# A change to a kernel

A Trainium2 kernel in raw Bass. Each change is traced through the code before it is run; then its result is given, and at the end why.

## The inputs

From the reference program:

~~~python
D_MODEL = 1024
BATCH = 1
SEQ = 512
DEPTH = 2
HEAD_DIM = 64
ROPE_THETA = 10000.0
EPS = 1e-6
N_MIXERS = 2
DIL_GROUPS = ((128, 1), (512, 4), (2048, 16))
N_DIL_GROUPS = len(DIL_GROUPS)
DIL_HEADS = D_MODEL // HEAD_DIM
DIL_WIDTH = DIL_HEADS * HEAD_DIM
DIL_IN = 3 * N_DIL_GROUPS * DIL_WIDTH + DIL_WIDTH
DIFF_HEADS = D_MODEL // HEAD_DIM // 2
DIFF_QK_DIM = HEAD_DIM
DIFF_V_DIM = 2 * HEAD_DIM
DIFF_WIDTH = DIFF_HEADS * DIFF_V_DIM
DIFF_QK_WIDTH = 2 * DIFF_HEADS * DIFF_QK_DIM
DIFF_IN = 2 * DIFF_QK_WIDTH + 2 * DIFF_WIDTH
Q_BLOCK = 128
N_DIL_LAYERS = (DEPTH + 1) // 2
N_DIFF_LAYERS = DEPTH // 2
DEPTH_2 = 1
CHUNK = 64
A_HEADS = 8
A_HEAD_DIM = 64
A_WIDTH = A_HEADS * A_HEAD_DIM
IDX_HEADS = 4
IDX_DIM = 64
TOPK_MAX = 256
REL_BUCKETS = 32
REL_MAX_DIST = 128
SSM_GROUPS = 16
SSM_GROUP_CH = 16
SSM_WIDTH = SSM_GROUPS * SSM_GROUP_CH
SSM_STATE = 64
DT_MIN = 0.001
DT_MAX = 0.1
MEM_TOKENS = 256
MEM_HEADS = 4
MEM_HEAD_DIM = 64
N_BRANCHES = 3
FFN_DIM = 2816
def setup_inputs(seed=0):
    out = dict(first_inputs(seed))
    for name, value in second_inputs(seed + 1).items():
        if name != "x":
            out[name + "_2"] = value
    return out
def setup_inputs(seed=0):
    import zlib
    import numpy as np
    out = dict(_drawn_inputs(seed))
    spreads = {}
    factors = {'diff_lambda_q2': 5.868,
     'diff_lambda_k2': 8.0,
     'ffn1_norm_2': 8.0,
     'mix_norm_2': 8.0,
     'a_q_gain_2': 8.0,
     'a_k_gain_2': 8.0,
     'rel_bias_2': 3.227,
     'ssm_lambda_re_2': 64.0,
     'ssm_lambda_im_2': 44.008,
     'ssm_log_dt_2': 48.264,
     'ssm_b_re_2': 62.32,
     'ssm_b_im_2': 62.656,
     'ssm_c_re_2': 63.424,
     'ssm_c_im_2': 62.68,
     'mem_norm_2': 8.0,
     'm_q_gain_2': 8.0,
     'm_k_gain_2': 8.0,
     'ffn2_norm_2': 22.655,
     'final_norm_2': 7.751,
     'diff_lambda_q1': 6.932,
     'diff_lambda_k1': 8.0}
    for name, (base, spread) in spreads.items():
        noise = np.random.default_rng([zlib.crc32(name.encode()), seed]).standard_normal(out[name].shape)
        drawn = base * np.exp(spread * noise) if base else spread * noise
        out[name] = __import__('jax').numpy.asarray(drawn.astype(out[name].dtype))
    for name, factor in factors.items():
        out[name] = (out[name] * factor).astype(out[name].dtype)
    return out
~~~

## The kernel

This version passes the check below. Parts that the changes do not touch are left out, as marked.

~~~python
import math
from collections import Counter, namedtuple
from contextlib import ExitStack
import numpy as np
import concourse.bass as bass
from concourse import mybir
P = 128
D = 1024
S = 512
NT = S // P
KC = D // P
KP = 2
PIECE = KP * 512
RAW = 4
SPLIT = 4
HD = 64
# ... lines 17 to 22 left out
ROW = HD + 2
# ... lines 24 to 28 left out
TOPK = min(256, S // 4)
# ... lines 30 to 37 left out
for _name, _n in (("ident", P), ("exchange", P), ("cos", S), ("sin", S), ("mask_first", 384), ("mask_band", 512),
                  ("mask_causal", 512), ("mask_16", P), ("mask_limit", P), ("onehot", 640)):
    CONSTS[_name] = (_at, _at + _n)
    _at += _n
N_CONSTS = _at
PARAMS = {}
_at = 0
for _name, _n in (("a_q_gain", 1), ("a_k_gain", 1), ("m_q_gain", 1), ("m_k_gain", 1),
                  ("lam_re", 8), ("lam_im", 8), ("log_dt", 8), ("ssm_d", 16), ("rel_bias", 8),
                  ("b_re", P), ("b_im", P), ("c_re", P), ("c_im", P), ("mem_gain", 8)):
    PARAMS[_name] = (_at, _at + _n)
    _at += _n
N_PARAMS = _at
ROWS = {}
_at = 0
for _name, _n in (("pre0", D), ("post0", D), ("pre1", D), ("post1", D), ("ffn1", D), ("mix", D), ("ffn2", D),
                  ("final", D), ("subln", P), ("lq1", HD), ("lk1", HD), ("lq2", HD), ("lk2", HD)):
    ROWS[_name] = (_at, _at + _n)
    _at += _n
N_ROWS = _at
FH = 12
ARENA = 22792
CH = 8
NCH = S // CH
GC = 16
KEPT = 2 * MEM + 2 * MEM
WIDE_AT = 6144
# ... lines 65 to 71 stand in the diff
Job = namedtuple("Job", "kind at n use")
Panel = namedtuple("Panel", "kind at n w cols K form src use needs base late")
Step = namedtuple("Step", "panel pieces k0 last end ahead look_at")
Piece = namedtuple("Piece", "w k0 kq c0 n parted split step halves landed home prior")
class Plan:
    def __init__(self):
        self.jobs, self.panels, self.steps, self.pieces = [], [], [], []
        self.count = Counter()
        self.bank = [0] * 8
        self.use_of = {}
        self.n_split, self.n_step = 0, 0
        self.n_ring, self.last_of = 0, [None] * SPLIT
        self.slot_landed = [0] * RAW
        self.parts = ((), (), (), ())
        self.hidden = 0
    def fill(self, b):
        self.bank[b] += 1
        return self.bank[b]
    def job(self, kind, *at, banks=()):
        n = self.count[kind]
        self.count[kind] += 1
        use = tuple(self.fill(b) for b in banks)
        self.use_of[kind, n] = use
        self.jobs.append(Job(kind, at, n, use))
        return use
    def piece(self, w, k0, kq, c0, n, parted, halves, wide, step=None):
        slot = len(self.pieces) % RAW
        self.slot_landed[slot] += 16 * halves
        home, prior = None, None
# ... lines 101 to 107 left out
        self.pieces.append(Piece(w, k0, kq, c0, n, parted, self.n_split, step, halves, self.slot_landed[slot], home, prior))
        self.n_split += 1 if parted else 0
        return len(self.pieces) - 1
    def panel(self, kind, w, c0, cols, form, at=(), K=KC, src="x", k_first=0, halves=1, after=(), base=0, late=((),) * 4,
              wide=(), look=(2, 2, 2), look_at=(0, 0, 0), order=None, needs=None, ready=None, per=2):
# ... lines 113 to 115 left out
        use = tuple(self.fill(base + b) for b in range(4))
# ... lines 117 to 143 left out
    def tile_parts(self, kind, n, b=None):
        b = 4 + 2 * (n % 2) if b is None else b
        use = self.job(kind, n, b, banks=(b, b + 1))
# ... lines 147 to 194 left out
    def tile(n):
        plan.job("norm_make", n)
        plan.tile_parts("norm_tile", n)
# ... lines 198 to 283 left out
    at = len(plan.panels) - 1
# ... lines 285 to 314 left out
    return behind
def gate_panels(plan, w, c0, layer):
    for c in range(2):
        yield from plan.panel("gate", w, c0 + c * 512, 512, "tile", at=(layer, c))
def dilated_layer(plan, begun):
    w = "dil_w_in"
    def projections(u):
        g, hf = u // 2, u % 2
        c = g * D + hf * 512
        if u == 0:
            yield from begun
        elif g < 2:
            yield from plan.panel("v", w, 6 * D + c, 512, "group" if g else "tile", at=(u,))
        yield from plan.panel("rope", w, c, 512, "feature", at=("q", u))
        yield from plan.panel("rope", w, 3 * D + c, 512, "feature", at=("k", u))
        plan.job("rope_end")
        if g < 2:
            return
        turns = []
        for m, _ in enumerate(plan.panel("vt", w, 6 * D + c, 512, "feature", at=(u,))):
            if m >= 4:
                turns.append(m - 4)
            while len(turns) > 1:
                plan.job("v_turn", u, turns.pop(0), banks=(6,))
            yield
# ... lines 340 to 350 stand in the diff
                    plan.job("d_score", u, p, 0, banks=(4, 5))
# ... lines 352 to 377 stand in the diff
        plan.job("d_store", u)
    def memory_squares():
        for n in range(2):
            plan.job("mem_in", n)
            for _ in range(4):
                yield
            plan.job("mem_norm", n)
            yield
    side = memory_squares()
    for u in range(6):
        interleave(projections(u), side, UNIT_RATIO)
        side = attention(u)
    def first_heads():
        plan.job("mix_load")
        for m in range(FIRST_HEADS):
            if m % 2 == 0 and m < 8:
                plan.job("mem_weigh", m // 2)
            yield
        plan.job("mix_ratio", 0)
        plan.job("mix_weight", 0)
    interleave(gate_panels(plan, w, 9 * D, 0), chain(side, first_heads()), GATE_RATIO)
    plan.job("mix_scale", 0)
    plan.job("row", "post0")
    plan.job("gain", "pre1")
    needs = [(), (), (), ()]
# ... lines 403 to 430 left out
        use = tuple(plan.fill(b) for b in (2, 3)) if first == 0 else use
# ... lines 432 to 443 left out
def differential_layer(plan):
# ... lines 445 to 451 left out
    def attention(u):
        jobs = [(hh, i) for hh in range(4) for i in range(NT)]
# ... lines 454 to 456 left out
        for n in range(N + 4):
# ... lines 458 to 464 left out
            if n >= 4:
                hh, i = jobs[n - 4]
                plan.job("f_values", u, hh, i, banks=(7,) if i == 0 else ())
                if i == NT - 1 and 4 * u + hh < 7:
                    plan.job("o_square", 4 * u + hh)
                if i == 0 and hh:
                    plan.job("o_mean", 4 * u + hh - 1)
# ... lines 472 to 494 left out
    plan.parts = (ready[0] + ready[1],) * NT
# ... lines 496 to 518 left out
    plan.parts = ((), (), (), ())
# ... lines 520 to 526 left out
def feed_forward(plan, w_in, w_out, side=iter(()), begun=None):
# ... lines 528 to 673 left out
        after = (("drained5", plan.use_of["m_back", NT - 1][0]),)
# ... lines 675 to 694 left out
    after = (("drained5", plan.use_of["s_back", NT - 1][0]),)
# ... lines 696 to 700 left out
    plan.parts = merged[1]
    return plan.panel("w_out", "w_out", 512, 512, "tile", at=(1,), wide=(0, 1, 2, 3), look=(6, 4), order=BY_TILE)
def make_plan():
    plan = Plan()
# ... lines 705 to 716 left out
    at = len(plan.panels) - 1
# ... lines 718 to 731 left out
def program(nc, I, out):
    ctx = ExitStack()
    with ctx:
# ... lines 735 to 747 left out
        xh = sb("xh", [P, KC, S], F32R)
        xl = sb("xl", [P, KC, S], F32R)
# ... lines 750 to 752 left out
        with nc.sbuf_tensor("hidden_hi", [P, FH, S], F32R) as hidden_hi, nc.sbuf_tensor("hidden_lo", [P, FH, S], F32R) as hidden_lo:
# ... lines 754 to 756 left out
        arena = sb("arena", [P, ARENA])
        bank = [ctx.enter_context(nc.psum_tensor(f"bank{i}", [P, 512], F32)) for i in range(8)]
        scratch = nc.dram_tensor("scratch_heads", (3, S, DIL_HEADS * ROW), F32, kind="Internal").ap()
        scratch_bias = nc.dram_tensor("scratch_bias", (8, 640), F32, kind="Internal").ap()
        scratch_gates = nc.dram_tensor("scratch_gates", (24, P, S), F32, kind="Internal").ap()
        scratch_table = nc.dram_tensor("scratch_table", (8, P, S), F32, kind="Internal").ap()
        scratch_mem = nc.dram_tensor("scratch_mem", (2, P, 512), F32, kind="Internal").ap()
        scratch_u = nc.dram_tensor("scratch_u", (S, 256), F32, kind="Internal").ap()
        plan = make_plan()
        jobs, panels, steps, pieces, use_of = plan.jobs, plan.panels, plan.steps, plan.pieces, plan.use_of
        filled = [sem(f"filled{b}") for b in range(8)]
        drained = [sem(f"drained{b}") for b in range(8)]
# ... lines 769 to 778 left out
        def carve(at, *shape):
            n = int(np.prod(shape))
            a = arena[:, at[0]:at[0] + n]
            at[0] += n
            assert at[0] <= ARENA, at[0]
            if len(shape) == 1:
                return a
            if len(shape) == 2:
                return a.rearrange("p (a b) -> p a b", a=shape[0])
            if len(shape) == 3:
                return a.rearrange("p (a b c) -> p a b c", a=shape[0], b=shape[1])
            return a.rearrange("p (a b c d) -> p a b c d", a=shape[0], b=shape[1], c=shape[2])
        def const(name, rows=P):
            a, b = CONSTS[name]
            return consts[0:rows, a:b]
        def param(name, i=None):
            a, b = PARAMS[name]
            return params[:, a:b] if i is None else params[:, a + i:a + i + 1]
        def tile(a, i):
            return a[:, i * P:(i + 1) * P]
        ident = const("ident")
        norm_ss, norm_rstd = small[:, 0:8], small[:, 8:16]
        square_tmp = arena[:, SQUARES_AT:SQUARES_AT + D]
        norm_tmp = arena[:, ARENA - KEPT - 2 * D:ARENA - KEPT].rearrange("p (a b) -> p a b", a=2)
        at = [0]
        QT, KT, VV = carve(at, 2, 4, S), carve(at, 2, 4, S), carve(at, 2, NT, 512)
        rope_a, rope_b = carve(at, 2, S), carve(at, 2, S)
# ... lines 806 to 811 stand in the diff
        at = [2 * 2 * 4 * S]
        heads = carve(at, NT, 3, DIL_HEADS * ROW)
        mins, corr, dens = [[small[:, a + b:a + c] for a in (16, 256)] for b, c in ((0, 16), (16, 64), (64, 112))]
        wide_split = [(wide_ring[:, i, 0, :], wide_ring[:, i, 1, :]) for i in range(5)]
        wide_split.append([a[:, FC - FH:FH, :].rearrange("p a b -> p (a b)") for a in (hidden_hi, hidden_lo)])
        at = [0]
        Y, y_tmp = carve(at, NT, D), carve(at, 512)
        row = arena[:, ARENA - KEPT:]
        late_ss = small[:, 248:252]
        at = [after_rope]
        E, f_pt, O, rowv = carve(at, 2, 2, S), carve(at, 2, S), carve(at, NT, D), carve(at, 4 * HD)
        o_sq, subln, o_rms = arena[:, ARENA - KEPT:ARENA - KEPT + 512], small[:, 211:212], small[:, 16:48]
        d_scores = [d_scores[:, 0, :], d_scores[:, 1, :], gain_row[:, 0:896]]
        E = [E[:, 0], E[:, 1], gain_row.rearrange("p (a b) -> p a b", a=2)]
        f_stat, neg_lam, lam2, inv_den = small[:, 256:268], small[:, 208:209], small[:, 209:211], small[:, 216:224]
        at = [2 * FH * S]
        ff_e, ff_hid = carve(at, 2, S), carve(at, 2, S)
        after_ff = at[0]
        kept = arena[:, ARENA - KEPT:ARENA]
        mkT = kept[:, 0:2 * MEM].rearrange("p (a b) -> p a b", a=2)
        mv = kept[:, 2 * MEM:KEPT].rearrange("p (a b) -> p a b", a=2)
        mem_kv, mem_tmp = carve(at, 2, 512), carve(at, D)
        memT = KT[:, 1].rearrange("p a (b n) -> p (a b) n", n=MEM)
        mem_out = KT[:, 1, 0:2, :]
        mem_rstd = [small[:, 240 + 2 * n:241 + 2 * n] for n in range(2)]
# ... lines 837 to 839 left out
        at = [after_ff + 2304]
        MT = carve(at, 16, P)
        table_tmp = carve(at, 2, 512)
# ... lines 843 to 853 left out
        at = [0]
        merged = carve(at, KC, S)
        qaT, qmT, U, gate_temp, kaT = carve(at, 4, S), carve(at, 2, S), carve(at, 16, NCH), carve(at, 2, S), carve(at, S)
        VK, o_tok = carve(at, NT, HD), carve(at, 512)
        choose = carve(at, 2048)
        h_work = [a.rearrange("p (h n) -> p h n", h=2) for a in (choose[:, 1024:2048], gain_row)]
        kdup = choose[:, 0:1024].rearrange("p (a b c) -> p a b c", a=NT, b=2)
        proj_k = carve(at, NT, 388)
        tiles_at, at_kept = at[0] - NT * 388, at[0]
        assert at[0] <= after_ff
        at = [0]
        qiT, proj_q, kiT = carve(at, 2, S), carve(at, NT, 512), carve(at, S)
        assert at[0] <= KC * S
        proj_qm = gate_temp.rearrange("p a (b c) -> p (a b) c", b=2)
        yT = U.rearrange("p (h a) b -> p h (a b)", h=2)
        at = [after_ff]
        at[0] += 1280
        z2 = carve(at, 2, S)
        at = [after_ff + 2304]
        h_pt = carve(at, 2, 2, S)
        uc_flat, X = carve(at, 2048), carve(at, 2, 8, NCH)
# ... lines 875 to 880 left out
        tanhs = [arena[:, a:a + S] for a in [tanh_at + S * i for i in range(6)] + [tiles_at, tiles_at + S]]
# ... lines 882 to 970 left out
        def tensor_program(T):
            def empty(b, use):
                if use > 1:
                    T.wait_ge(drained[b], use - 1)
            def mac(s, b, half=None):
# ... lines 976 to 979 left out
                cols = slice(0, S) if half is None else slice(half * 2 * P, (half + 1) * 2 * P)
                if st.k0 == 0:
                    empty(pb, p.use[b])
# ... lines 983 to 1018 left out
            def turn_tile(job, src):
                for c in range(2):
                    b = job.at[1] + c
                    empty(b, job.use[c])
                    for k in range(4):
                        ins = T.transpose(tile(bank[b], k), tile(src, 4 * c + k), ident)
                    ins.then_inc(filled[b], 1)
            def d_score(job, u, p, half):
                g, buf = u // 2, u % 2
                if p == 0 and half == 0:
                    T.wait_ge(roped, 8 * (u + 1))
                q, k = [[a[64 * c:64 * c + 64, buf, p, :] for c in range(2)] for a in (QT, KT)]
                spans = spans_of[min(g, 1)]
                tiles_ = range(NT) if g else (2 * half, 2 * half + 1)
                for c in range(2):
                    empty(4 + c, job.use[c])
                for i in tiles_:
                    a, n = spans[i]
                    a -= spans[tiles_[0]][0]
                    k0 = i * P if g else max(0, i - 1) * P
                    for c in range(2):
                        ins = T.matmul(bank[4 + c][:, a:a + n], tile(q[c], i), k[c][:, k0:k0 + n], start=True, stop=True)
                        if i == tiles_[-1]:
                            ins.then_inc(filled[4 + c], 1)
            def d_turn(job, u, hh):
                T.wait_ge(d_exped, job.n + 1)
                empty(6, job.use[0])
                for blk in range(4):
                    ins = T.transpose(tile(bank[6], blk), tile(d_scores[(8 * u + hh) % 3], blk), ident)
                ins.then_inc(filled[6], 1)
            def d_rest(job, u, hh):
                empty(6, job.use[0])
# ... lines 1051 to 1065 stand in the diff
                empty(6, job.use[0])
                for i in range(NT):
                    ins = T.transpose(tile(bank[6], i), tile(rope_a[:, j % 2, :], i), ident)
                ins.then_inc(filled[6], 1)
            def f_score(job, u, hh, i):
                buf, nk = u % 2, (i + 1) * P
                T.wait_ge(roped, 48 + 8 * (u + 1))
                for c in range(2):
                    off = 64 * c
                    empty(4 + c, job.use[c])
                    T.matmul(bank[4 + c][:, 0:nk], tile(QT[off:off + 64, buf, hh, :], i), KT[off:off + 64, buf, hh, 0:nk],
                             start=True, stop=True).then_inc(filled[4 + c], 1)
            def f_turn(job, u, hh, i):
                T.wait_ge(f_combined, job.n + 1)
                empty(6, job.use[0])
                for k in range(i + 1):
                    ins = T.transpose(tile(bank[6], k), tile(E[job.n % 3][:, 0, :], k), ident)
                ins.then_inc(filled[6], 1)
            def f_values(job, u, hh, i):
                buf, s = u % 2, job.n % 2
                T.wait_ge(drained[6], use_of["f_turn", job.n][0])
                if hh == 0 and i == 0:
                    T.wait_ge(drained[3], value_use[6 + u][3])
                if i == 0:
                    empty(7, job.use[0])
                for k in range(i + 1):
                    ins = T.matmul(tile(bank[7], i), tile(f_pt[:, s, :], k), VV[:, buf, k, hh * P:(hh + 1) * P], start=(k == 0), stop=(k == i))
                if i == NT - 1:
                    ins.then_inc(filled[7], 1)
            def mem_kv_mac(s, use):
# ... lines 1096 to 1098 left out
                if st.k0 == 0:
                    T.wait_ge(mem_weighed, KC)
                    for n in range(2):
                        empty(2 + n, use[n])
# ... lines 1103 to 1111 left out
            def mem_keys(job, n):
                T.wait_ge(mem_keyed, n + 1)
                empty(6, job.use[0])
                for j in range(2):
                    ins = T.transpose(tile(bank[6], j), tile(mem_kv[:, n, :], j), ident)
                ins.then_inc(filled[6], 1)
            def bias_table(job):
                for m, (lo, hi) in enumerate(((0, 512), (512, 640))):
                    empty(4 + m, job.use[m])
# ... lines 1121 to 1124 left out
            def k_make(job, f):
                if f == 0:
                    T.wait_ge(tables_made, 1)
                for g2 in range(2):
                    b, rows = 4 + g2, slice(64 * g2, 64 * g2 + 64)
                    empty(b, job.use[g2])
# ... lines 1131 to 1135 left out
            def p_turn(job, f):
                b = 4 + f % 2
                empty(b, job.use[0])
                for i in range(4):
                    ins = T.transpose(tile(bank[b], i), W_state[:, i % 2, 2 * f + i // 2, :], ident)
                ins.then_inc(filled[b], 1)
            def turn_chunks(b, use, sources_):
                empty(b, use)
                for n in range(NT):
                    ins = T.transpose(tile(bank[b], n), sources_(n), ident)
                ins.then_inc(filled[b], 1)
            def bias_head(job, h):
                T.wait_ge(hank_landed[h % 2], 16 * (h // 2 + 1))
                empty(6, job.use[0])
                T.matmul(bank[6][:, :], const("exchange"), hank[:, h % 2, :], start=True, stop=True).then_inc(filled[6], 1)
            def m_score(job, i):
# ... lines 1152 to 1154 left out
                for c in range(2):
                    empty(5 + c, job.use[c])
# ... lines 1157 to 1162 left out
            def m_turn(job, i):
                T.wait_ge(drained[6], use_of["m_score", i][1])
                for kb, tb in enumerate((7, 4)):
                    empty(tb, job.use[kb])
                    for n in range(4):
                        ins = T.transpose(tile(bank[tb], n), m_work[:, i % 2, n, kb * P:(kb + 1) * P], ident)
                    ins.then_inc(filled[tb], 1)
            def m_values(job, i):
                T.wait_ge(drained[7], use_of["m_turn", i][0])
                T.wait_ge(drained[4], use_of["m_turn", i][1])
                empty(7, job.use[0])
                for n in range(4):
                    h = 2 * (n % 2) + n // 2
                    for kb in range(2):
                        ins = T.matmul(bank[7][:, h * HD:(h + 1) * HD], tile(h_pt[:, i % 2, kb, :], n), mv[:, kb, h * HD:(h + 1) * HD],
                                       start=(kb == 0), stop=(kb == 1))
                ins.then_inc(filled[7], 1)
            def m_back(job, i):
                T.wait_ge(drained[7], use_of["m_values", i][0])
                empty(5, job.use[0])
                for j in range(2):
                    ins = T.transpose(tile(bank[5], j), tile(o_mem[:, i % 2, :], j), ident)
                ins.then_inc(filled[5], 1)
            def i_score(job, b, j):
# ... lines 1187 to 1191 left out
                for c in range(2):
                    empty(5 + c, job.use[c])
# ... lines 1194 to 1196 left out
            def s_score(job, b, j):
# ... lines 1198 to 1201 left out
                for c in range(2):
                    empty(5 + c, job.use[c])
# ... lines 1204 to 1213 left out
            def s_turn(job, b, j):
                T.wait_ge(s_exped, job.n + 1)
                for c in range(2):
                    tb = 7 - c
                    empty(tb, job.use[c])
                    for k in range(b + 1):
                        ins = T.transpose(tile(bank[tb], k), tile(h_work[job.n % 2][:, c, :], k), ident)
                    ins.then_inc(filled[tb], 1)
            def s_values(job, b, j):
                for c in range(2):
                    T.wait_ge(drained[7 - c], use_of["s_turn", job.n][c])
                if j == 0:
                    empty(4, job.use[0])
                for c in range(2):
                    h = 2 * j + c
                    for k in range(b + 1):
                        ins = T.matmul(bank[4][:, h * HD:(h + 1) * HD], tile(h_pt[:, job.n % 2, c, :], k), VK[:, k, :], start=(k == 0), stop=(k == b))
                if j == 3:
                    ins.then_inc(filled[4], 1)
            def s_back(job, b):
                T.wait_ge(drained[4], use_of["s_values", 4 * b][0])
                empty(5, job.use[0])
                for j in range(4):
                    ins = T.transpose(tile(bank[5], j), tile(o_tok, j), ident)
                ins.then_inc(filled[5], 1)
            def ss_turn(job, r):
                T.wait_ge(u_ordered, 2 * r + 2)
                empty(4 + r, job.use[0])
                for i in range(8):
                    g = 8 * r + i
                    ins = T.transpose(bank[4 + r][:, i * NCH:(i + 1) * NCH], u_by_group[:, g * P:(g + 1) * P], const("ident", NCH)[:, 0:NCH])
                ins.then_inc(filled[4 + r], 1)
            def ss_in(job, comp):
# ... lines 1247 to 1249 left out
                empty(4, job.use[0])
# ... lines 1251 to 1254 left out
            def ss_out(job, f):
# ... lines 1256 to 1259 left out
                for h, b in enumerate((4, 7)):
                    empty(b, job.use[h])
# ... lines 1262 to 1271 left out
            def ss_back(job, half):
# ... lines 1273 to 1275 left out
                empty(4, job.use[0])
                for s in range(CH):
                    ins = T.transpose(bank[4][:, s * NCH:(s + 1) * NCH], UC[:, s, half * P:(half + 1) * P], const("ident", NCH)[:, 0:NCH])
                ins.then_inc(filled[4], 1)
            for job in jobs:
# ... lines 1281 to 1286 left out
                    mac(*a)
                elif kind == "norm_tile":
                    T.wait_ge(normed, job.n + 1)
                    turn_tile(job, norm_tmp[:, a[0] % 2, :])
                elif kind == "warm":
                    n, b, count = a
                    for c in range(2):
                        empty(b + c, plan.use_of["mix", n][c])
                    for _ in range(count):
                        T.matmul(bank[b][:, :], ident, const("cos"), start=True, stop=True)
                elif kind == "mix":
                    T.wait_ge(mixed, job.n + 1)
                    turn_tile(job, mix[:, a[0] % 2, :])
                elif kind == "o_turn":
                    h = a[0]
                    T.wait_ge(o_weighed, h + 1)
                    empty(4 + h % 4, job.use[0])
                    for n in range(NT):
                        ins = T.transpose(tile(bank[4 + h % 4], n), tile(O[:, n, :], h), ident)
                    ins.then_inc(filled[4 + h % 4], 1)
                elif kind == "d_score":
                    d_score(job, *a)
                elif kind == "d_turn":
                    d_turn(job, *a)
                elif kind == "d_rest":
# ... lines 1312 to 1317 stand in the diff
                    f_score(job, *a)
                elif kind == "f_turn":
                    f_turn(job, *a)
                elif kind == "f_values":
                    f_values(job, *a)
                elif kind == "mem_kv":
                    mem_kv_mac(*a)
                elif kind == "mem_keys":
                    mem_keys(job, *a)
                elif kind == "bias_table":
                    bias_table(job)
                elif kind == "k_make":
                    k_make(job, *a)
                elif kind == "p_turn":
                    p_turn(job, *a)
                elif kind == "qm_turn":
                    T.wait_ge(qm_normed, 1)
                    turn_chunks(6 + a[0], job.use[0], lambda n: proj_qm[:, n, a[0] * P:(a[0] + 1) * P])
                elif kind == "k_turn":
                    T.wait_ge(k_normed, 1)
                    turn_chunks(5, job.use[0], lambda n: kdup[:, n, 1, :])
                    turn_chunks(6, job.use[1], lambda n: kdup[:, n, 0, :])
                elif kind == "qi_turn":
                    turn_chunks(6 + a[0], job.use[0], lambda n: proj_k[:, n, 64 + a[0] * P:64 + (a[0] + 1) * P])
                elif kind == "q_turn":
# ... lines 1343 to 1372 left out
        def vector_program(V):
# ... lines 1374 to 1391 left out
            def consume(p, o):
                psum = bank[o][:, 0:S if p.form == "feature" else p.cols]
# ... lines 1394 to 1483 left out
            def d_score(job, u, p, half):
                g, st = u // 2, stage[:, u % 2]
                if p == 0 and half == 0 and u >= 2:
                    V.wait_ge(stored[u % 2], 16 * (u // 2))
                for c in range(2):
                    hh, b = 2 * p + c, 4 + c
                    sc = d_scores[(8 * u + hh) % 3]
                    V.wait_ge(filled[b], job.use[c])
                    if g == 0:
                        base, n = ((0, 384), (384, 512))[half]
                        V.scalar_tensor_tensor(sc[:, base:base + n], bank[b][:, 0:n], HD ** -0.5, const("mask_band" if half else "mask_first"),
                                               ALU.mult, ALU.add).then_inc(drained[b], 1)
                        if half:
                            V.wait_ge(drained[b], job.use[c])
                            V.tensor_reduce(st[:, 0:1, hh, ROW - 1], sc[:, 0:P], AX.X, ALU.max, negate=True)
                            V.tensor_reduce(st[:, 1:4, hh, ROW - 1], sc[:, P:896].rearrange("p (a b) -> p a b", a=3),
                                            AX.X, ALU.max, negate=True).then_inc(d_scored, 1)
                    else:
                        m = const("mask_causal")[:, 384:512] if g == 1 else const("mask_16")
                        V.scalar_tensor_tensor(sc[:, 0:512].rearrange("p (a b) -> p a b", a=NT), bank[b][:, :].rearrange("p (a b) -> p a b", a=NT),
                                               HD ** -0.5, m.unsqueeze(1).to_broadcast([P, NT, P]), ALU.mult, ALU.add).then_inc(drained[b], 1)
                        V.wait_ge(drained[b], job.use[c])
                        V.tensor_reduce(st[:, :, hh, ROW - 1], sc[:, 0:512].rearrange("p (a b) -> p a b", a=NT), AX.X, ALU.max,
# ... lines 1507 to 1530 left out
            def mix_scale(n):
                H, b = heads_of(n), n % 2
                V.wait_ge(weights_made, n + 1)
                for g, k in ((0, DIL_HEADS), (1, ACT_HEADS)) if n else ((0, DIL_HEADS), (1, DIL_HEADS), (2, DIL_HEADS)):
                    w = corr[b][:, g * 16:g * 16 + k].unsqueeze(2).to_broadcast([P, k, HD])
                    V.tensor_tensor(H[:, g, 0:k, 0:HD], H[:, g, 0:k, 0:HD], w, ALU.mult).then_inc(heads_scaled, 1)
            def mix_sum(n):
# ... lines 1538 to 1544 left out
                V.tensor_tensor(m, H[:, 0, :, 0:HD], H[:, 1, :, 0:HD], ALU.add).then_inc(v_step, own.up())
                V.wait_ge(v_step, own.n)
                V.tensor_tensor(m, m, H[:, 2, :, 0:HD], ALU.add).then_inc(heads_mixed, 1)
# ... lines 1548 to 1551 left out
            def lambda_():
                V.wait_ge(row_landed, 48)
                for m in range(2):
                    a = 2 * m * HD
                    V.tensor_tensor(rowv[:, a:a + HD], rowv[:, a:a + HD], rowv[:, a + HD:a + 2 * HD], ALU.mult).then_inc(v_step, own.up())
                    V.wait_ge(v_step, own.n)
                    ins = V.tensor_reduce(lam2[:, m:m + 1], rowv[:, a:a + HD], AX.X, ALU.add)
# ... lines 1559 to 1565 left out
            def f_score(job, u, hh, i):
                s, nk = job.n % 3, (i + 1) * P
                for c in range(2):
                    V.wait_ge(filled[4 + c], job.use[c])
                    V.scalar_tensor_tensor(E[s][:, c, 0:nk], bank[4 + c][:, 0:nk], HD ** -0.5, const("mask_causal")[:, 384 - i * P:512],
# ... lines 1571 to 1573 left out
            def f_combine(job, u, hh, i):
                s, nk = job.n % 3, (i + 1) * P
                den = f_stat[:, 4 * s + 2:4 * s + 4]
                keep_den = inv_den[:, 4 * (hh % 2) + i:4 * (hh % 2) + i + 1]
# ... lines 1578 to 1584 left out
            def f_values(job, u, hh, i):
                if i == NT - 1:
                    h = 4 * u + hh
                    inv = inv_den[:, 4 * (hh % 2):4 * (hh % 2) + 4].unsqueeze(2).to_broadcast([P, NT, P])
# ... lines 1589 to 1604 left out
            def head_means(a, stat, tmp):
# ... lines 1606 to 1609 left out
                V.tensor_scalar(stat, stat, 1.0 / HD, EPS, ALU.mult, ALU.add).then_inc(head_meaned, heads_meaned.up())
                return heads_meaned.n
            def head_scale(a, stat, n, made_):
                V.wait_ge(head_rstd_made, n)
                V.tensor_tensor(a, a, stat.unsqueeze(2).to_broadcast([P, stat.shape[-1], HD]), ALU.mult).then_inc(made_, 1)
            def norm_heads(a, stat, tmp, made_):
                head_scale(a, stat, head_means(a, stat, tmp), made_)
            def by_head(a):
                return a.rearrange("p (h d) -> p h d", d=HD)
# ... lines 1619 to 1714 left out
            def k_place():
# ... lines 1716 to 1719 left out
                V.tensor_tensor(t, const("ident", GC)[:, 0:GC].unsqueeze(1).to_broadcast([GC, 16, GC]),
# ... lines 1721 to 1723 left out
            def k_norm():
                norm_heads(proj_k[:, :, 0:HD], norm_stat[:, 32:36], by_head(choose[:, 1024:1280]), v_step)
                own.up()
                V.wait_ge(v_step, own.n)
                for m, c0 in ((0, 0), (1, 320)):
                    for half in range(2):
                        V.tensor_copy(kdup[:, :, m, half * HD:(half + 1) * HD], proj_k[:, :, c0:c0 + HD])
# ... lines 1731 to 1759 left out
            def m_score(job, i):
# ... lines 1761 to 1766 left out
                V.tensor_scalar(nm, nm, HD ** -0.5, None, ALU.mult).then_inc(m_maxed, 1)
            def m_values(job, i):
# ... lines 1769 to 1774 left out
                V.tensor_tensor(o_mem[:, i % 2, :].rearrange("p (j c d) -> p j c d", j=2, c=2),
                                bank[7][:, 0:256].rearrange("p (j c d) -> p j c d", j=2, c=2),
                                den.rearrange("p (c j) -> p j c", c=2).unsqueeze(3).to_broadcast([P, 2, 2, HD]), ALU.mult).then_inc(drained[7], 1)
            def s_score(job, b, j):
# ... lines 1779 to 1785 left out
                for c in range(2):
                    V.wait_ge(filled[5 + c], job.use[c])
                    V.scalar_tensor_tensor(h_work[m][:, c, 0:nk], bank[5 + c][:, 0:nk], HD ** -0.5, bias_sel[:, m, c, 0:nk], ALU.mult,
# ... lines 1789 to 1794 left out
            def s_values(job, b, j):
                if j == 3:
# ... lines 1797 to 1803 left out
                    V.tensor_tensor(o_tok.rearrange("p (h d) -> p h d", h=8), bank[4][:, :].rearrange("p (h d) -> p h d", h=8),
                                    den.unsqueeze(2).to_broadcast([P, 8, HD]), ALU.mult).then_inc(drained[4], 1)
# ... lines 1806 to 1839 left out
            for job in jobs:
# ... lines 1841 to 1849 left out
                    n = a[0]
                    mean_of((norm_rstd[:, 4 + n:5 + n], norm_ss[:, 4 + n:5 + n]), D, squared, job.n + 1, meaned)
                elif kind in ("norm_make", "out_tile"):
                    n = a[0]
                    count = job.n + 1 + (plan.count["norm_make"] if kind == "out_tile" else 0)
                    V.wait_ge(rstd_made, count)
                    if count <= NT:
                        V.wait_ge(first_gain_landed, 16)
                    else:
                        V.wait_ge(gain_landed, 16 * ((count - 1) // NT))
                    dst = x[:, n, :] if kind == "out_tile" else norm_tmp[:, n % 2, :]
                    if kind == "norm_make" and n >= 2:
                        V.wait_ge(filled[turn_bank[job.n - 2] + 1], use_of["norm_tile", job.n - 2][1])
                    V.scalar_tensor_tensor(dst, x[:, n, :], norm_rstd[:, 4 + n:5 + n], gain_row[:, :], ALU.mult, ALU.mult).then_inc(normed, 1)
                elif kind == "scale_y":
                    scale_y(job, a[0])
                elif kind == "add_y":
                    add_y(job, a[0])
                elif kind == "d_score":
                    d_score(job, *a)
                elif kind == "d_turn":
                    s = a[1] % 2
                    V.wait_ge(filled[6], job.use[0])
                    V.tensor_copy(d_pt[:, s, 0:4, :].rearrange("p a b -> p (a b)"), bank[6][:, :]).then_inc(drained[6], 1)
                elif kind == "d_rest":
# ... lines 1875 to 1883 stand in the diff
                    mix_weight(a[0])
                elif kind == "mix_scale":
                    mix_scale(a[0])
                elif kind == "mix_sum":
                    mix_sum(a[0])
                elif kind == "mix":
                    mix_tile(a[0])
                elif kind == "lower":
                    lower_tile(*a)
                elif kind == "lambda":
                    lambda_()
                elif kind == "f_score":
                    f_score(job, *a)
                elif kind == "f_combine":
                    f_combine(job, *a)
                elif kind == "f_values":
                    f_values(job, *a)
                elif kind == "o_mean":
                    o_mean(a[0])
                elif kind == "o_weigh":
                    o_weigh(a[0])
                elif kind == "o_lower":
                    o_lower(job, a[0])
                elif kind == "lot" and a[0] == 1:
                    V.wait_ge(filled[3], panels[[i for i, p in enumerate(panels) if p.kind == "down"][1 + 4 * (job.n // 2)]].use[3])
# ... lines 1909 to 1931 left out
                elif kind == "k_turn":
                    V.tensor_scalar(w_idx.rearrange("p (n h) -> p n h", n=NT), proj_k[:, :, 384:388], HD ** -0.5 * 4 ** -0.5, None,
# ... lines 1934 to 1978 left out
        def scalar_program(A):
# ... lines 1980 to 1997 left out
            def consume(p, o):
                psum = bank[o][:, 0:S if p.form == "feature" else p.cols]
# ... lines 2000 to 2003 left out
                elif p.kind == "v":
                    A.wait_ge(filled[o], p.use[o])
                    A.copy(VV[:, p.at[0] % 2, o, :], psum).then_inc(drained[o], 1)
# ... lines 2007 to 2031 left out
                elif p.kind == "keep":
# ... lines 2033 to 2038 left out
                    else:
                        if p.at[0] == "k":
                            A.copy(VK[:, o, :], psum[:, HD:2 * HD])
                            A.copy(proj_k[:, o, 0:HD], psum[:, 0:HD])
                            A.copy(proj_k[:, o, HD:], psum[:, 2 * HD:]).then_inc(drained[o], 1)
# ... lines 2044 to 2086 left out
            def d_exp(job, u, hh):
                spans, st, sc = spans_of[min(u // 2, 1)], stage[:, u % 2], d_scores[(8 * u + hh) % 3]
                A.wait_ge(d_scored, job.n + 1)
                for i in range(NT):
                    a, n = spans[i]
                    ins = A.activation(sc[:, a:a + n], sc[:, a:a + n], ACT.Exp, bias=st[:, i, hh, ROW - 1:ROW], accum_out=st[:, i, hh, ROW - 2:ROW - 1])
                ins.then_inc(d_exped, 1)
            def f_exp(job, u, hh, i):
# ... lines 2095 to 2143 left out
            def m_score(job, i):
                nm, dn = m_max[:, 4 * (i % 2):4 * (i % 2) + 4], m_den[:, 4 * i:4 * i + 4]
                A.wait_ge(m_maxed, i + 1)
                for n in range(4):
                    ins = A.activation(m_work[:, i % 2, n, :], bank[5 + n // 2][:, (n % 2) * MEM:(n % 2 + 1) * MEM], ACT.Exp, scale=HD ** -0.5,
# ... lines 2149 to 2160 left out
            def load_bias(n):
# ... lines 2162 to 2169 left out
                A.dma_start(bias_sel[:, n % 2, :, 0:nk], scratch_table[2 * j:2 * j + 2, :, S - nk:S].rearrange("h p n -> p h n")).then_inc(bias_landed[n % 2], 16)
            for job in jobs:
# ... lines 2172 to 2199 left out
                elif kind == "mix_weight" and a[0]:
                    n = a[0]
                    A.wait_ge(weights_made, n + 1)
                    for g, h in [(1, h) for h in range(ACT_HEADS, DIL_HEADS)] + [(2, h) for h in range(DIL_HEADS)]:
                        o_ = heads[:, n, g, h * ROW:h * ROW + HD]
# ... lines 2205 to 2212 left out
                elif kind == "v_turn":
                    u, j = a
                    copy_out(6, job.use[0], VV[:, u % 2, :, j * P:(j + 1) * P], bank[6][:, :].rearrange("p (a b) -> p a b", a=NT))
# ... lines 2216 to 2288 left out
                elif kind == "choose_first":
                    A.copy(ident_r, ident).then_inc(ident_rounded, 1)
# ... lines 2291 to 2315 left out
                    z = X[:, a[0]].rearrange("p a b -> p (a b)")
                    A.activation(z, z, ACT.Tanh, scale=math.sqrt(2 / math.pi)).then_inc(gelu_tanhed, 1)
        def gpsimd_program(G):
            seen = Tally()
            rows = Tally()
            heads_done = Tally()
            silus = Tally()
            fetched = Tally()
            def splits(limit):
                while seen.n < min(limit, len(pieces)):
                    p = seen.n
                    seen.up()
                    q = pieces[p]
                    if q.parted:
                        G.wait_ge(rounded, q.split + 1)
                        hi, lo = [r[:, 0:q.kq * q.n] for r in split_home(q)]
                        G.tensor_tensor(lo, raw_ring[:, p % RAW, 0:q.kq * q.n], hi.bitcast(F32), ALU.subtract).then_inc(lowered, 1)
            def load_row(name, dst, landed_):
                a, b = ROWS[name]
                G.dma_start(dst, I["rows"][0, a:b].partition_broadcast(P)).then_inc(landed_, 16)
            def rstd(dst, meaned_, value, made_):
                G.wait_ge(meaned_, value)
                G.tensor_tensor(dst, dst, minus_half[:, 0:dst.shape[-1]], ALU.pow).then_inc(made_, 1)
            def head_rstd(stat):
                heads_done.up()
                rstd(stat, head_meaned, heads_done.n, head_rstd_made)
# ... lines 2342 to 2348 stand in the diff
                if DIL[g] == 16:
                    for rr in range(4):
                        G.dma_start(rows_.rearrange("(i r) l c -> r l i c", r=4)[rr], st[32 * rr:32 * rr + 32]).then_inc(stored[buf], 16)
                elif DIL[g] == 4:
                    G.dma_start(rows_.rearrange("i p c -> p i c"), st).then_inc(stored[buf], 16)
                else:
                    G.dma_start(rows_[0].rearrange("(i p) c -> p i c", p=P), st).then_inc(stored[buf], 16)
            for job in jobs:
                kind, a = job.kind, job.at
                if kind == "begin":
                    G.memset(minus_half[:, :], -0.5).then_inc(halves_set, 1)
                    G.wait_ge(halves_set, 1)
                elif kind == "lower_to":
                    splits(a[0])
                elif kind == "settled":
                    G.wait_ge(consts_landed, 32)
                elif kind == "mac":
                    if place(*a) == steps[a[0]].look_at:
                        splits(steps[a[0]].ahead)
                elif kind == "gain":
                    G.wait_ge(normed, NT * (job.n + 1))
                    if a[0] == "ffn2":
                        G.wait_ge(filled[6], use_of["s_turn", 15][1])
                    load_row(a[0], gain_row[:, :], gain_landed)
                elif kind == "row":
# ... lines 2374 to 2382 left out
                elif kind == "mix_load":
                    for buf in range(2):
                        G.wait_ge(stored[buf], 16 * (1 + 1 + 4))
# ... lines 2386 to 2437 left out
                elif kind == "bias_load":
# ... lines 2439 to 2443 left out
                    G.dma_start(hank[:, h % 2, :], bass.AP(scratch_bias.tensor, h * 640, [[1, P], [1, S]])).then_inc(hank_landed[h % 2], 16)
# ... lines 2445 to 2472 left out
def shape_constants():
# ... lines 2474 to 2477 left out
    put("ident", np.eye(P, dtype=np.float32))
    put("exchange", np.eye(P, dtype=np.float32)[::-1])
    freqs = np.float32(10000.0) ** (-np.arange(0, HD, 2, dtype=np.float32) / np.float32(HD))
    ang = np.arange(S, dtype=np.float32)[:, None] * freqs[None, :].astype(np.float32)
    f = np.arange(P) % 32
    put("cos", np.cos(ang).astype(np.float32).T[f])
    sign = np.where(np.arange(P) % HD < 32, -1.0, 1.0).astype(np.float32)
# ... lines 2485 to 2505 left out
def kernel(**inputs):
# ... lines 2507 to 2518 left out
    put("log_dt", chunks(np.repeat(a["ssm_log_dt_2"][0], HD)))
# ... lines 2520 to 2537 left out
    arrays, I = {}, {}
# ... lines 2539 to 2541 left out
        I[name] = nc.dram_tensor("in_" + name, v.shape, F32, kind="ExternalInput").ap()
    out = nc.dram_tensor("out_0", (S, D), F32, kind="ExternalOutput").ap()
    program(nc, I, out)
    result = run(nc, [arrays], core_ids=[0])
    return result.results[0]["out_0"].reshape(1, S, D)
~~~

## The check

Each version is built for the chip and then run in the instruction-level simulator with its race detector on. The run must end, and the outputs must be finite and agree with the reference within bounds. A version can fail by a data race, a semaphore race, a deadlock, NaN or inf, wrong values, a read of memory that it has not written, or a refusal by the build. The simulator fills memory that was never written with NaN and refuses most reads of bytes that still belong to an earlier tile.

## Change 1, to the kernel above

~~~diff
--- before.py
+++ after.py
@@ -65,7 +65,7 @@
 SQUARES_AT = 18688
 COEF_PARTS, TABLE_PARTS = 18, 17
 SCAN_ROOM, FIRST_ROOM = 5.5, 5.0
-UNIT_RATIO, GATE_RATIO, FIRST_HEADS = 0.88, 2.5, 14
+UNIT_RATIO, GATE_RATIO, FIRST_HEADS = 0.97, 2.5, 14
 MAC_TIME, RAW_TIME = 2.7, 1.7
 VALUE_LEAD, HEAD_RATIO = 3, 2.0
 HEAD_RATES = [2.2] * 5 + ([2.6] * 4 + [1.3] * 4) * 2
@@ -340,11 +340,12 @@
         plan.job("v_turn", u, turns.pop(0), banks=(6,))
     def attention(u):
         g = u // 2
-        for slot in range(4 * 4 + (6 if g else 5)):
+        alone = u == 5
+        for slot in range(4 * 4 + (6 if alone else 7)):
             p, r = divmod(slot, 4)
             if r == 0:
-                if p >= 2 and g == 0:
-                    plan.job("d_values", u, 2 * p - 3, banks=(7,))
+                if p >= 2 and not alone:
+                    plan.job("d_values", u, p - 2, banks=(7,))
                 if 1 <= p <= 4:
                     plan.job("d_turn", u, 2 * p - 2, banks=(6,))
                 if p < 4:
@@ -352,26 +353,27 @@
                     if g:
                         plan.job("d_exp", u, 2 * p)
             elif r == 1:
-                if p and g == 0:
+                if 1 <= p <= 4 and g == 0:
                     plan.job("d_rest", u, 2 * p - 2, banks=(6,))
                 if p < 4 and g == 0:
                     plan.job("d_score", u, p, 1, banks=(4, 5))
                     plan.job("d_exp", u, 2 * p)
                 elif p < 4:
                     plan.job("d_exp", u, 2 * p + 1)
-                if p >= 2 and g:
-                    plan.job("d_values", u, 2 * p - 3, banks=(7,))
+                if p >= 2 and alone:
+                    plan.job("d_alone", u, 2 * p - 3, banks=(7,))
             elif r == 2:
                 if p < 4 and g == 0:
                     plan.job("d_exp", u, 2 * p + 1)
-                if p:
+                if 1 <= p <= 4:
                     plan.job("d_turn", u, 2 * p - 1, banks=(6,))
-                    if g == 0:
-                        plan.job("d_values", u, 2 * p - 2, banks=(7,))
-            elif p and g == 0:
-                plan.job("d_rest", u, 2 * p - 1, banks=(6,))
-            elif p:
-                plan.job("d_values", u, 2 * p - 2, banks=(7,))
+                if p >= 2 and not alone:
+                    plan.job("d_back", u, p - 2, banks=(7,))
+            else:
+                if 1 <= p <= 4 and g == 0:
+                    plan.job("d_rest", u, 2 * p - 1, banks=(6,))
+                if 1 <= p <= 4 and alone:
+                    plan.job("d_alone", u, 2 * p - 2, banks=(7,))
             if u == 5 and slot == 14:
                 plan.job("mem_load")
             yield
@@ -806,6 +808,7 @@
         after_rope = at[0]
         d_scores, d_pt = carve(at, 2, 896), carve(at, 2, 7, P)
         stage = carve(at, 2, NT, 8, ROW)
+        d_out = carve(at, S)
         mix_gate = [arena[:, a:a + D] for a in (0, D, 4 * S * 2, 4 * S * 2 + D)]
         at = [4 * S]
         mix = carve(at, 2, D)
@@ -1051,15 +1054,29 @@
                 for blk in range(4, 7):
                     ins = T.transpose(tile(bank[6], blk - 4), tile(d_scores[(8 * u + hh) % 3], blk), ident)
                 ins.then_inc(filled[6], 1)
-            def d_values(job, u, hh):
-                buf, s = u % 2, hh % 2
+            def d_values(job, u, p):
+                buf = u % 2
                 blocks = blocks_of[min(u // 2, 1)]
-                T.wait_ge(drained[6], use_of["d_rest" if u < 2 else "d_turn", job.n][0])
+                T.wait_ge(drained[6], use_of["d_rest" if u < 2 else "d_turn", 8 * u + 2 * p + 1][0])
                 empty(7, job.use[0])
                 for i in range(NT):
                     for m, (blk, kt) in enumerate(blocks[i]):
-                        ins = T.matmul(bank[7][:, i * HD:(i + 1) * HD], d_pt[:, s, blk, :], VV[:, buf, kt, hh * HD:(hh + 1) * HD],
-                                       start=(m == 0), stop=(m == len(blocks[i]) - 1))
+                        for c in range(2):
+                            hh = 2 * p + c
+                            ins = T.matmul(tile(bank[7][HD * c:HD * c + HD], i), VV[:, buf, kt, hh * HD:(hh + 1) * HD], d_pt[:, c, blk, :],
+                                           start=(m == 0), stop=(m == len(blocks[i]) - 1))
+                ins.then_inc(filled[7], 1)
+            def d_alone(job, u, hh):
+                buf, s = u % 2, hh % 2
+                T.wait_ge(drained[6], use_of["d_turn", 8 * u + hh][0])
+                empty(7, job.use[0])
+                for i in range(NT):
+                    ins = T.matmul(bank[7][:, i * HD:(i + 1) * HD], d_pt[:, s, i, :], VV[:, buf, i, hh * HD:(hh + 1) * HD], start=True, stop=True)
+                ins.then_inc(filled[7], 1)
+            def d_back(job, u, p):
+                empty(7, job.use[0])
+                for i in range(NT):
+                    ins = T.transpose(tile(bank[7], i), tile(d_out, i), ident)
                 ins.then_inc(filled[7], 1)
             def v_turn(job, u, j):
                 T.wait_ge(drained[j], vt_use[u][j])
@@ -1312,6 +1329,10 @@
                     d_rest(job, *a)
                 elif kind == "d_values":
                     d_values(job, *a)
+                elif kind == "d_alone":
+                    d_alone(job, *a)
+                elif kind == "d_back":
+                    d_back(job, *a)
                 elif kind == "v_turn":
                     v_turn(job, *a)
                 elif kind == "f_score":
@@ -1875,9 +1896,17 @@
                     V.wait_ge(filled[6], job.use[0])
                     V.tensor_copy(d_pt[:, a[1] % 2, 4:7, :].rearrange("p a b -> p (a b)"), bank[6][:, 0:3 * P]).then_inc(drained[6], 1)
                 elif kind == "d_values":
+                    V.wait_ge(filled[7], job.use[0])
+                    V.tensor_copy(d_out, bank[7][:, :]).then_inc(drained[7], 1)
+                elif kind == "d_alone":
                     u, hh = a
                     V.wait_ge(filled[7], job.use[0])
                     V.tensor_copy(stage[:, u % 2, :, hh, 0:HD], bank[7][:, 0:NT * HD].rearrange("p (a b) -> p a b", a=NT)).then_inc(drained[7], 1)
+                elif kind == "d_back":
+                    u, p = a
+                    V.wait_ge(filled[7], job.use[0])
+                    V.tensor_copy(stage[:, u % 2, :, 2 * p:2 * p + 2, 0:HD],
+                                  bank[7][:, :].rearrange("p (i c d) -> p i c d", i=NT, c=2)).then_inc(drained[7], 1)
                 elif kind == "mix_ratio":
                     mix_ratio(a[0])
                 elif kind == "mix_weight":
@@ -2342,7 +2371,7 @@
             def store_heads(u):
                 g, hf, buf = u // 2, u % 2, u % 2
                 st = stage[:, buf]
-                G.wait_ge(drained[7], use_of["d_values", 8 * u + 7][0])
+                G.wait_ge(drained[7], use_of["d_alone", 7][0] if u == 5 else use_of["d_back", 4 * u + 3][0])
                 G.wait_ge(d_exped, 8 * u + 8)
                 rows_ = scratch[g].rearrange("(l r) c -> r l c", r=DIL[g])
                 rows_, st = rows_[:, :, hf * 8 * ROW:(hf + 1) * 8 * ROW], st.rearrange("p i a b -> p i (a b)")
~~~

### Trace

1. The diff, in order.
   - `UNIT_RATIO` goes from 0.88 to 0.97. This is a pacing constant for interleaving `projections(u)` with `attention(u-1)`.
   - `attention`: 23 slots for u = 0..4 and 22 for u = 5. `d_values` becomes one job per head pair, with a new `d_back` per pair. u = 5 keeps per-head work as `d_alone`. All of these use bank 7.
   - Arena: `d_out = carve(at, S)` follows `stage`.
   - TensorE: `d_values` writes transposed results into partitions 64c..64c+63 of bank 7. `d_alone` is the old form. `d_back` transposes `d_out` into bank 7. The dispatch gains both names.
   - VectorE: `d_values` copies bank 7 to `d_out`, `d_alone` copies to `stage` as before, and `d_back` copies a pair to `stage`.
   - GpSimd: `store_heads` waits on the last `d_back`, or on `d_alone` 7.

2. Schedule for u < 5.
   - `range(23)` ends at p = 5, r = 2.
   - `d_values(u, p - 2)` at r = 0 for p = 2..5 gives pairs 0..3. `d_back(u, p - 2)` at r = 2 for p = 2..5 gives pairs 0..3, the last one in slot 22.
   - `d_turn` is limited to 1 <= p <= 4, so heads are 0, 2, 4, 6 at r = 0 and 1, 3, 5, 7 at r = 2. `d_rest` runs at r = 1 and r = 3 for g = 0 only, in head order.
   - Every pair and head occurs once.

3. Schedule for u = 5.
   - `range(22)` ends at p = 5, r = 1.
   - `d_alone` takes head 2p - 2 at r = 3 (p = 1..4: 0, 2, 4, 6) and 2p - 3 at r = 1 (p = 2..5: 1, 3, 5, 7). In time the order is 0, 1, ..., 7, so job n equals hh.
   - This is the old order for g > 0, and `mem_load` stays at slot 14.

4. Indices into `use_of`.
   - `d_turn` n runs 8u + hh over all units, and `d_rest` the same for u < 2. The new wait names `8 * u + 2 * p + 1`, the second head of the pair: u = 0, p = 0 gives 1; u = 4, p = 3 gives 39.
   - At p = 2, r = 0, `d_rest` of head 1 was planned at p = 1, r = 3, so the awaited event lies earlier in the job order.
   - `d_back` n is 4u + p, so `4 * u + 3` is the last of the unit. `d_alone` 7 exists.

5. Can a `d_pt` slot be overwritten before the pair is consumed?
   - Pair p needs slots 0 and 1 together. At p = 2, r = 0 the order is `d_values(u, 0)`, then `d_turn(u, 2)`. VectorE writes slot 0 only after `filled[6]` from that turn.
   - The Trainium skill (TensorE) states that matmuls start and complete in program order, so the pair's matmuls are finished by then.
   - Head 3 refills slot 1 at r = 2, later still. In the middle, p = 4: pair 2 (heads 4, 5) before turns 6 and 7. Last, p = 5: no turn follows in this unit; unit u + 1 turns later.
   - Closed by the order of the two `plan.job` calls at r == 0.

6. Is all of `d_pt` written when `d_values` reads it?
   - The wait is on `drained[6]`. Each bank 6 fill passes `empty(6, use)`, so reaching the use of head 2p + 1 means that all earlier bank 6 copies have finished, those of head 2p included. Interleaved `v_turn` copies on ScalarE take part in the same count and cannot run ahead.

7. Matmul arithmetic and legality.
   - lhsT is `VV[:, buf, kt, hh * HD:...]`, [128 keys, 64]; rhs is `d_pt[:, c, blk, :]`, [128 keys, 128 queries]. The output is [64, 128] at partition 0 or 64, tile i of bank 7, holding d by query.
   - Four tiles of 128 columns over both halves fill 128 x 512 fp32, exactly one bank, so VectorE reads nothing unwritten.
   - The start partitions 0 and 64 are legal column tiles, and the row span is 128 for both.

8. Do the interleaved accumulation groups spoil each other?
   - For g = 0, i = 1 the order is c = 0 start, c = 1 start, c = 0 stop, c = 1 stop. Head 0 lies on quadrants 0 and 1, head 1 on quadrants 2 and 3.
   - The PSUM page of the Trainium skill has `first_mm` clear the bank only over the quadrants written and calls groups in different quadrants independent. The start for tile i + 1 clears bits of finished tiles only, not data.
   - Different column tiles may share a bank. The suspicion closes. The last instruction is c = 1 of tile 3, and it carries the `filled[7]` increment after all others.

9. Bank 7 and `d_out`, first trips, taking `d_values` use 1.
   - TensorE fills and `filled[7]` = 1. VectorE waits for it, copies to `d_out`, and increments `drained[7]` to 1. `d_back` has use 2: `empty` waits `drained[7]` >= 1, so `d_out` is complete before the transposes read it, and the bank has been read.
   - VectorE takes `filled[7]` = 2, copies to `stage`, and drains to 2. The next `d_values`, use 3, waits for 2.
   - Can the next copy overwrite `d_out` under the transposes? VectorE waits for `filled[7]` = 3, whose matmuls follow the `d_back` transposes on TensorE; these complete in order. Closed by `V.wait_ge(filled[7], job.use[0])`.
   - All jobs share one list and each new wait names an earlier job, so no cycle appears.

10. Layout after `d_back`.
    - `d_out` partition is 64c + d, column 128i + q. The transpose puts q on partitions and 64c + d in columns of tile i.
    - `"p (i c d) -> p i c d"` with i = 4, c = 2 gives [128, 4, 2, 64], matching `stage[:, u % 2, :, 2 * p:2 * p + 2, 0:HD]`. Heads are 2p + c on both sides.
    - Columns 64 and 65 of each row, the sum and the maximum, stay untouched.

11. Arena sum in words.
    - QT and KT 8192, VV 4096 → 12288, two rope buffers 2048 → 14336, `d_scores` 1792 → 16128, `d_pt` 1792 → 17920, `stage` 4224 → 22144, `d_out` 512 → 22656.
    - ARENA is 22792, so 136 words (544 bytes per partition) remain and the `carve` assertion holds.

12. Overlays on words 22144..22656.
    - `square_tmp` ends at 19712. `heads` ends at 8192 + 12672 = 20864.
    - `kept` and `row` begin at ARENA - KEPT. The value of `MEM` is left out; with MEM_TOKENS, 256, they begin at 21768 and cover `d_out`, as they already cover the end of `stage`. `norm_tmp` then ends at 21768.
    - Could `row` "post0" land while `d_out` is live? The job is planned after `mix_load`, where GpSimd waits `stored[buf]` >= 96 for both buffers; 16 + 16 + 64 agrees. The u = 5 store waited for `d_alone` 7, whose bank 7 fills follow the last `d_back`. So `d_out` is dead by then.
    - The destination of `mem_in` is left out. `o_sq` belongs to the next layer.

13. `stage` reuse and storing.
    - `d_score` with u >= 2 waits `stored[u % 2]` before the unit's `d_back` writes, and VectorE runs them in that order.
    - `store_heads` waits for the final `d_back` drain and `d_exped` 8u + 8, so the DMA reads complete rows.

14. Score buffers and values.
    - Head 2p + 1 overwrites the slot of head 2p - 2. Its turn still precedes `d_score(p, 0)` and its `d_rest` still precedes `d_score(p, 1)`, which writes from column 384.
    - `VV` for u + 2 is projected after attention(u) has been issued, assuming `interleave`, which is left out, drains its side. The gap between `VV` and the first values job is covered by `empty` on banks 0..3 and 6.
    - `d_alone` replaces `blocks_of[1]` by (i, i); `k0 = i * P if g` shows one diagonal block per tile.

15. Weighing. No fault stands. The riskiest new access is the transposes' read of `d_out` together with its overwrite by the next pair. `empty(7, job.use[0])` in `d_back` closes the first, and the next `filled[7]` wait closes the second. The residue is left-out code that might still name old `d_values` indices or use the `d_out` words early. The forecast is a pass.

Verdict before the run: it passes the check (chance of passing: 86 in 100).

### Result

The version passed the check.

## Why change 1 passed

A near version failed with a data race:

~~~text
RaceCondition: Single-core race (core 0)
READ(arena) without proper synchronization with prior op WRITE(arena) which is DVE instruction #63, but this READ is only synchronized with DVE instructions through #62.
Prior Instruction I-12858 : DVE TensorCopy wait:S[filled6]>=7 out=[dt.float32@arena_set+16128:[[22792, 128], [1, 512]]] in=[dt.float32@bank6_set:[[512, 128], [1, 512]]]  update:S[drained6]++1
[cut]
~~~

From that version to this one:

~~~diff
--- before.py
+++ after.py
@@ -342,8 +342,8 @@
         g = u // 2
         alone = u == 5
-        for slot in range(4 * 4 + (6 if alone else 7 if g else 8)):
+        for slot in range(4 * 4 + (6 if alone else 7)):
             p, r = divmod(slot, 4)
             if r == 0:
-                if p >= 2 and g and not alone:
+                if p >= 2 and not alone:
                     plan.job("d_values", u, p - 2, banks=(7,))
                 if 1 <= p <= 4:
@@ -354,6 +354,4 @@
                         plan.job("d_exp", u, 2 * p)
             elif r == 1:
-                if p >= 2 and g == 0:
-                    plan.job("d_values", u, p - 2, banks=(7,))
                 if 1 <= p <= 4 and g == 0:
                     plan.job("d_rest", u, 2 * p - 2, banks=(6,))
@@ -370,11 +368,9 @@
                 if 1 <= p <= 4:
                     plan.job("d_turn", u, 2 * p - 1, banks=(6,))
-                if p >= 2 and g and not alone:
+                if p >= 2 and not alone:
                     plan.job("d_back", u, p - 2, banks=(7,))
             else:
                 if 1 <= p <= 4 and g == 0:
                     plan.job("d_rest", u, 2 * p - 1, banks=(6,))
-                if p >= 2 and g == 0:
-                    plan.job("d_back", u, p - 2, banks=(7,))
                 if 1 <= p <= 4 and alone:
                     plan.job("d_alone", u, 2 * p - 2, banks=(7,))
~~~

The most fragile point is the two-slot `d_pt`: a pair needs slots 0 and 1 together, and the next `d_turn` refills slot 0. At `r == 0` the plan issues `d_values` for pair `p - 2` before `d_turn` of head `2 * p - 2`. TensorE therefore runs the pair's matmuls before the transposes whose `filled[6]` lets VectorE write slot 0. The TensorE skill page says matmuls start and complete in program order, so the refill follows the read.

The near version put `d_values` for g = 0 at `r == 1`, after that turn. At p = 2, VectorE's copy of head 2 stood before the read of pair 0. The read's bank 6 wait is only for `d_rest` of head 1, an earlier bank 6 use.

The message fits: the blamed TensorCopy writes 512 words at 16128, which is `d_pt` slot 0, blocks 0 to 3, and the read is synchronized through DVE #62, not #63. It does not print the reader; likely it is `d_values`. Its `filled6>=7` fits head 2 if two earlier norm tiles filled bank 6 (1, 3), then turn 0, rest 0, turn 1, rest 1, turn 2.

An added wait for that copy alone would not mend that version: pair 0 would then read head 2's weights. That consequence was not run. The rule comes from code order and the skill page.

On a chip. No chip run of this version is shown, and a pass in the simulator leaves that open.

The trace in hindsight. The forecast was right. Step 5 decided it: it asked whether a `d_pt` slot can be refilled before its pair is consumed, and closed this with the order of the two `plan.job` calls at `r == 0`, exactly the order the near version lacked for g = 0. Step 11's sum puts `d_pt` at 16128, the address in the message.



Step 8 rests on `blocks_of`, step 12 on `MEM` and the destination of `mem_in`, and step 14 on `interleave` and `blocks_of`, all left out. The pass settles, for the simulator only, the doubts about old `d_values` indices and early use of the `d_out` words.

To carry over. When jobs are merged so that one consumer needs both slots of a two-slot buffer, check that the plan issues this consumer before the producer that refills the first slot; a wait on the pair's own last fill does not cover that refill.
